# A change to a kernel

A Trainium2 kernel in raw Bass. Each change is traced through the code before it is run; then its result is given, and at the end why.

## The inputs

From the reference program:

~~~python
D_MODEL = 1024
BATCH = 1
SEQ = 128
DEPTH = 2
DEC_BATCH = 1
DEC_SEQ = 128
PAST_LEN = 128
GRID_W = 64
HD = 64
A_HEADS = 8
A_KV_HEADS = 2
A_GROUP = A_HEADS // A_KV_HEADS
WINDOW = 128
BLK = 128
B_HEADS = 4
B_HD = 64
C_HEADS = 8
C_NOPE = 64
C_ROPE = 32
C_V = 64
Q_LORA = 256
KV_LORA = 128
BRANCH_A = A_HEADS * HD
BRANCH_B = B_HEADS * 2 * B_HD
BRANCH_C = C_HEADS * C_V
IN_SPLITS = (A_HEADS * HD, A_KV_HEADS * HD, A_KV_HEADS * HD,
             B_HEADS * 2 * B_HD, B_HEADS * 2 * B_HD, B_HEADS * 2 * B_HD,
             Q_LORA, KV_LORA, C_ROPE, 3 * D_MODEL)
IN_COLS = sum(IN_SPLITS)
N_EXPERTS = 64
TOP_K = 6
N_GROUPS = 8
TOPK_GROUPS = 4
F_EXPERT = 256
F_SHARED = 256
ROUTED_SCALE = 2.5
QBLK = 128
ROPE_BASE = 10000.0
EPS = 1e-6
NEG = -1e30
kernel_name = "hybrid_diffusion_prefix_trunk_step"
~~~

The reference program's inputs, by name, type and shape:

~~~text
x_prompt: float32 [1, 128, 1024]
x_sample: float32 [1, 128, 1024]
cache_swa_k: float32 [1, 2, 128, 2, 64]
cache_swa_v: float32 [1, 2, 128, 2, 64]
cache_dif_k: float32 [1, 2, 128, 4, 2, 64]
cache_dif_v: float32 [1, 2, 128, 4, 128]
cache_mla_ckv: float32 [1, 2, 128, 128]
cache_mla_kpe: float32 [1, 2, 128, 32]
c: float32 [1, 1024]
c_ctx: float32 [1024]
w_mod: float32 [2, 1024, 6144]
b_mod: float32 [2, 6144]
norm_attn_pre: float32 [2, 1024]
norm_attn_post: float32 [2, 1024]
norm_ffn_pre: float32 [2, 1024]
norm_ffn_post: float32 [2, 1024]
w_in: float32 [2, 1024, 5792]
swa_sink: float32 [2, 8]
dif_lq1: float32 [2, 64]
dif_lk1: float32 [2, 64]
dif_lq2: float32 [2, 64]
dif_lk2: float32 [2, 64]
dif_subln: float32 [2, 128]
mla_q_norm: float32 [2, 256]
mla_w_uq: float32 [2, 256, 768]
mla_kv_norm: float32 [2, 128]
mla_w_ukv: float32 [2, 128, 1024]
w_branch_a: float32 [2, 512, 1024]
w_branch_b: float32 [2, 512, 1024]
w_branch_c: float32 [2, 512, 1024]
w_out: float32 [2, 1024, 1024]
router_w: float32 [2, 1024, 64]
router_bias: float32 [2, 64]
moe_w_gate: float32 [2, 64, 1024, 256]
moe_w_up: float32 [2, 64, 1024, 256]
moe_w_down: float32 [2, 64, 256, 1024]
shared_w_gate: float32 [2, 1024, 256]
shared_w_up: float32 [2, 1024, 256]
shared_w_down: float32 [2, 256, 1024]
~~~

## The kernel

This version passes the check below. Parts that the changes do not touch are left out, as marked.

~~~python
import math
from contextlib import ExitStack
import numpy as np
import concourse.bass as bass
from concourse import mybir
from concourse.bass import ds
F32 = mybir.dt.float32
I32 = mybir.dt.int32
BF16 = mybir.dt.bfloat16
U32 = mybir.dt.uint32
ALU = mybir.AluOpType
ACT = mybir.ActivationFunctionType
X = mybir.AxisListType.X
P = 128
D = 1024
KC = D // P
T = 256
DEPTH = 2
GRID_W = 64
ROPE_BASE = 10000.0
EPS = 1e-6
A_HEADS, A_KV, HD = 8, 2, 64
B_HEADS = 4
C_HEADS, C_NOPE, C_ROPE, C_V = 8, 64, 32, 64
C_QK = C_NOPE + C_ROPE
Q_LORA, KV_LORA = 256, 128
N_EXPERTS, N_GROUPS, TOP_K, TOPK_GROUPS, F_EXPERT = 64, 8, 6, 4, 256
ROUTED_SCALE = 2.5
CAP, LIGHT = 64, 32
SEG = 32
SEGMENTS = P // SEG
HALF = D // 2
BRANCH_BANKS = (0, 2, 6)
HALVES = (slice(0, HALF), slice(HALF, D))
FIXED = 4
HEAVY = (N_EXPERTS - FIXED) // 3
GROUPS = FIXED // 2 + HEAVY
SORTED = HEAVY * SEGMENTS
UNSEEN = 2 * T
QA, KA, VA = 0, 512, 640
QD, KD, VD = 768, 1280, 1792
QC, KVC, KPE, GL = 2304, 2560, 2688, 2720
RING_SLOTS = 12
# ... lines 44 to 50 stand in the diff
L_GL01, L_UQ, L_GL, L_BR, L_OUT, L_SH = 35, 37, 38, 48, 54, 58
PAR_ROWS = 68
SUMS = 16
ROOT_SCALE = -0.375
Z_JOBS, Z_QC, Z_KVC, Z_VD, Z_GL = 23, 7, 8, 9, 11
PREP_JOBS = 25
PREP_FROM_PE = (0, 1, 6, 7, 8, 9, 10, *range(13, PREP_JOBS))
NORMS = 2
UNITS = 18
VECTOR_STEPS = (264, 259)
PASS_STEPS = 6
TAIL_STEPS = 13
ATT = [(br, t, g) for br in "ABC" for t, n in ((0, 2), (1, 4)) for g in range(n)]
def expert_slot(g, part, e):
    if g < FIXED // 2:
        return 6 * g + 2 * part + e
    return 3 * FIXED + 9 * (g - FIXED // 2) + 3 * part + e
def segment_expert(g, i):
    return (0, 0, 1, 1)[i] if g < FIXED // 2 else (0, 0, 1, 2)[i]
def projections_out(job):
    return job + 1 + (job >= 2) + (job >= Z_KVC)
def rope_tables(dim, rows, first):
    half = dim // 4
    inv = (np.float32(ROPE_BASE) ** (-np.arange(half, dtype=np.float32) / np.float32(half))).astype(np.float32)
    tok = np.arange(P)
    pos = np.stack([tok // GRID_W, tok % GRID_W]).astype(np.float32)
    cos, sin = np.ones((P, P), np.float32), np.zeros((P, P), np.float32)
    for r in range(first, rows):
        j = (r - first) % dim
        axis, i = j // (2 * half), j % (2 * half)
        angle = pos[axis] * inv[i % half]
        cos[r], sin[r] = np.cos(angle), np.sin(angle) * (-1.0 if i < half else 1.0)
    return cos, sin
# ... lines 84 to 86 left out
def constants():
# ... lines 88 to 90 left out
    tables.append(np.tile(np.eye(N_EXPERTS, dtype=np.float32), (2, 1)))
# ... lines 92 to 96 left out
    expert = np.arange(P) % N_EXPERTS
    tables.append(np.stack([N_EXPERTS - 1 - expert, expert >= FIXED, expert, expert], axis=1).astype(np.float32))
    lam = [[0.8 - 0.6 * math.exp(-0.3 * l), 1.0 - (0.8 - 0.6 * math.exp(-0.3 * l))] for l in range(DEPTH)]
    return np.concatenate(tables, axis=1), np.array(lam, np.float32)
def hybrid_layers(nc, a, o):
    with ExitStack() as ctx:
        def sb(name, shape, dt=F32):
            return ctx.enter_context(nc.sbuf_tensor(name, shape, dt))
        def sem(name):
            return ctx.enter_context(nc.semaphore(name))
        PS = ctx.enter_context(nc.psum_tensor("PS", [P, 8, 512], F32))
        ring = sb("ring", [P, RING_SLOTS, 2048])
# ... lines 109 to 136 left out
        ranks = sb("ranks", [P, 2, FIXED])
# ... lines 138 to 141 left out
        region = sb("region", [P, 23936])
        def view(at, *dims):
            n = math.prod(dims)
            v = region[:, at:at + n]
            if len(dims) == 2:
                return v.rearrange("p (a b) -> p a b", a=dims[0])
            if len(dims) == 3:
                return v.rearrange("p (a b c) -> p a b c", a=dims[0], b=dims[1])
            return v
        gates = view(0, 24, T)
# ... lines 152 to 177 left out
        qcn = view(21760, 2, T)
        ckvT = view(22272, 384)
        state = view(22784, 800)
        od = view(22784, 2 * B_HEADS, P)
        od_sq = view(23808, P)
        merged = view(12288, KC, T)
        merge_t = view(22272, 2, T)
        rw = view(21760, KC, N_EXPERTS)
        postb = view(19456, 2, D)
        xn1 = view(8192, 2, D)
        xn2 = view(6144, 2, D)
        scaled = view(14336, 2, D)
        moe_scaled = view(6144, 2, D)
        h2x = view(3072, 2, D)
        gaten = view(5120, 2, N_EXPERTS)
        w_shared_down = view(8192, 2, D)
        hot = view(15552, 2, T)
        hotT = view(16064, 2, P)
        hotw = view(17152, 2, P)
        listT = view(22272, 2 * T)[0:N_EXPERTS]
        place = view(22784, SORTED)[0:N_EXPERTS]
        above = view(22864, N_EXPERTS)[0:N_EXPERTS]
        key_row, key_left = view(22928, N_EXPERTS), view(22992, N_EXPERTS)
        key_top = view(23056, 8)
        key_column, sort_rank = view(23064, 1)[0:N_EXPERTS], view(23065, 1)[0:N_EXPERTS]
        key_most, key_light = view(23066, 1), view(23067, 1)
        order_i = view(23072, SORTED).bitcast(I32)
        lists = view(23152, 2, 2, SORTED)
        zeros = view(23472, 320).bitcast(BF16)
        xe = view(12480, KC, P)
        hid_rows = view(13504, 2 * P)
        hid = view(13760, 2, P)
# ... lines 210 to 216 stand in the diff
        h2T = view(17408, KC, T)
        r_score, r_bias = view(2048, 2, N_EXPERTS), view(2176, 2, N_EXPERTS)
        r_top = view(2304, 2 * N_GROUPS, 8)
        r_gs, r_grep = view(2432, 2, 12), view(2456, 2, 12)
        r_g8, r_gm = view(2480, 2, 8), view(2496, 2, 8)
        r_mask, r_mrep = view(2512, 2, 66), view(2644, 2, 66)
        r_m8, r_sum = view(2776, 2, 8), view(2792, 2)
        r_np = view(2795, 1)
# ... lines 225 to 231 stand in the diff
            sem("params_in"), sem("weights_in"), sem("caches_in"), sem("lam_loaded"), sem("rw_in"))
        x_ready = sem("x_ready")
        start_tr, cond_exp, cond_ready = sem("start_tr"), sem("cond_exp"), sem("cond_ready")
        params_free, params_tr = sem("params_free"), sem("params_tr")
        mod_done, mod_staged, mod_tr, mod_read, mod_ready = (
            sem("mod_done"), sem("mod_staged"), sem("mod_tr"), sem("mod_read"), sem("mod_ready"))
        sq_ready, ssq_ready, ssq_read, lora_ready = (
            sem("sq_ready"), sem("ssq_ready"), sem("ssq_read"), sem("lora_ready"))
        x_in, post_in, post_sums, rows_out, postb_in = (
            sem("x_in"), sem("post_in"), sem("post_sums"), sem("rows_out"), sem("postb_in"))
        sum_done, xn_ready, xn_tr, h_act, h_dve = (
            sem("sum_done"), sem("xn_ready"), sem("xn_tr"), sem("h_act"), sem("h_dve"))
        z_done, z_ev = sem("z_done"), sem("z_ev")
        prep_done, prep_ev = sem("prep_done"), sem("prep_ev")
        sink_exp = sem("sink_exp")
        lam_dot, lam_exp = sem("lam_dot"), sem("lam_exp")
        scores_done, negm_ready, prob_exp, prob_ready, prob_tr, probT_ready, pv_done, o_ready = (
            sem("scores_done"), sem("negm_ready"), sem("prob_exp"), sem("prob_ready"), sem("prob_tr"),
            sem("probT_ready"), sem("pv_done"), sem("o_ready"))
        od_sum, od_scaled, od_tr, od_ready = sem("od_sum"), sem("od_scaled"), sem("od_tr"), sem("od_ready")
        branch_done, merged_ready = sem("branch_done"), sem("merged_ready")
        wout_done, x1_ready = sem("wout_done"), sem("x1_ready")
        parts_ready, logits_done = sem("parts_ready"), sem("logits_done")
        router_done, route_exp = sem("router_done"), sem("route_exp")
        htok_tr, htok_ready = sem("htok_tr"), sem("htok_ready")
        shid_tr, shid_ready = sem("shid_tr"), sem("shid_ready")
        shared_gu, shared_tanh, shared_hid = sem("shared_gu"), sem("shared_tanh"), sem("shared_hid")
        shared_in, shared_out, zeros_ready, statics_done, ranks_read = (
            sem("shared_in"), sem("shared_out"), sem("zeros_ready"), sem("statics_done"), sem("ranks_read"))
        sel_ready, gw_ready, npass_ready = sem("sel_ready"), sem("gw_ready"), sem("npass_ready")
        counts_done, ranksT_done, gatesT_done, listT_ready = sem("counts_done"), sem("ranksT_done"), sem("gatesT_done"), sem("listT_ready")
        place_ready, order_done, order_ready, lists_done, lists_ready = (
            sem("place_ready"), sem("order_done"), sem("order_ready"), sem("lists_done"), sem("lists_ready"))
        hotT_ready, hotw_ready, hot_tr = sem("hotT_ready"), sem("hotw_ready"), sem("hot_tr")
        xe_tr, xe_ready, gu_done, tanh_ready, hid_ready, hid_tr, hidT_ready, down_done, og_ready, hot_ready = (
            sem("xe_tr"), sem("xe_ready"), sem("gu_done"), sem("tanh_ready"), sem("hid_ready"), sem("hid_tr"),
            sem("hidT_ready"), sem("down_done"), sem("og_ready"), sem("hot_ready"))
        comb_half, comb_done = ([sem(f"{name}{t}") for t in range(2)] for name in ("comb_half", "comb_done"))
        vector_step = sem("vector_step")
        pass_step, expert_step, tail_step, start_step = (
            sem("pass_step"), sem("expert_step"), sem("tail_step"), sem("start_step"))
        state_out, taken = sem("state_out"), sem("taken")
        y_out = sem("y_out")
        block = ctx.enter_context(nc.Block())
        blocks, expert_blocks = a["blocks"], a["expert_blocks"]
        def at_layer(ap, l):
            return ap[ds(l, 1)]
        def slot_cols(n, width):
# ... lines 280 to 287 stand in the diff
        def _(sp):
# ... lines 289 to 306 stand in the diff
                def experts_pass(base, first=False):
                    for g in range(GROUPS):
                        if first and g == 1:
                            shared_weights()
                        if g < FIXED // 2:
                            experts = [l * N_EXPERTS + 2 * g + e for e in range(2)]
                        else:
                            if g == FIXED // 2:
                                sp.wait_ge(order_ready, l + 1)
                                apart(sp)
                            first = SEGMENTS * (g - FIXED // 2)
                            experts = [sp.value_load(order_i[0:1, first + c:first + c + 1], min_val=FIXED, max_val=N_EXPERTS - 1) + l * N_EXPERTS
# ... lines 319 to 332 stand in the diff
            for i, name in enumerate(("y_prompt", "y_prompt", "y_sample", "y_sample")):
                cols = slice(i % 2 * HALF, (i % 2 + 1) * HALF)
                sp.wait_ge(x_ready, DEPTH * 4 + i + 1)
                sp.dma_start(o[name][0][:, cols], xr[:, i // 2, cols]).then_inc(y_out, 16)
            sp.wait_ge(y_out, 64)
        @block.gpsimd
        def _(pool):
            crow = view(2048, D)
            pool.dma_start(ident, a["consts"][:, 0:P]).then_inc(consts_in, 16)
            pool.dma_start(crow[0:KC, 0:P], a["c_ctx"].rearrange("(k p) -> k p", p=P)).then_inc(start_in, 16)
            pool.dma_start(crow[KC:2 * KC, 0:P], a["c"].rearrange("o (k p) -> (o k) p", p=P)).then_inc(start_in, 16)
            pool.dma_start(xr[:, 0, :], a["x_prompt"][0]).then_inc(x_in, 16)
            pool.dma_start(xr[:, 1, :], a["x_sample"][0]).then_inc(x_in, 16)
            for l in range(DEPTH):
                pool.wait_ge(params_free, l + 1)
                apart(pool)
                r = 0
                for name, n in (("b_mod", 48), ("norm_attn_pre", 8), ("norm_ffn_pre", 8),
                                ("mla_q_norm", 2), ("mla_kv_norm", 1), ("dif_subln", 1)):
                    pool.dma_start(prow[r:r + n, :], at_layer(a[name], l).rearrange("o (k p) -> (o k) p", p=P)).then_inc(params_in, 16)
                    r += n
                if l == 0:
                    pool.wait_ge(start_tr, 1)
                    apart(pool)
                    pool.wait_ge(x_in, 32)
                    pool.sem_inc(x_ready, 4)
                pool.wait_ge(x_ready, (l + 1) * 4)
                apart(pool)
                pool.wait_ge(mod_staged, l * 3 + 1)
                apart(pool)
                pool.dma_start(st_kb, at_layer(a["cache_dif_k"][0], l).rearrange("o s h m d -> s (o h m d)")).then_inc(caches_in, 16)
                pool.dma_start(st_ka, at_layer(a["cache_swa_k"][0], l).rearrange("o s h d -> s (o h d)")).then_inc(caches_in, 16)
                pool.dma_start(st_ckv, at_layer(a["cache_mla_ckv"][0], l).rearrange("o s d -> s (o d)")).then_inc(caches_in, 16)
# ... lines 366 to 374 left out
                pool.dma_start(sink[:], at_layer(a["swa_sink"], l).broadcast_to([P, A_HEADS])).then_inc(lam_loaded, 16)
                pool.dma_start(rbias[:], at_layer(a["router_bias"], l).broadcast_to([P, N_EXPERTS])).then_inc(lam_loaded, 16)
                pool.dma_start(w_ukv.rearrange("p h n -> p (h n)"), at_layer(a["mla_w_ukv"], l).rearrange("o p n -> p (o n)")).then_inc(weights_in, 16)
                pool.dma_start(post_pack.rearrange("p k n -> p (k n)"), at_layer(a["post_pack"], l).rearrange("o p n -> p (o n)")).then_inc(post_in, 16)
                pool.wait_ge(z_ev, l * projections_out(Z_JOBS - 1) + projections_out(Z_VD + 1))
                apart(pool)
                pool.dma_start(at_layer(o["swa_v"][0], l).rearrange("o s h d -> s (o h d)"), vA[:, 0, :]).then_inc(state_out, 16)
                pool.dma_start(at_layer(o["dif_v"][0], l).rearrange("o s h d -> s (o h d)"), vB[:, 0, :]).then_inc(state_out, 16)
                pool.wait_ge(post_sums, l + 1)
                apart(pool)
                for g in range(MOD_BATCH):
                    pool.dma_start(post_rows[:, :, g * T:(g + 1) * T].rearrange("w t n -> t w n"), post_sb[32 * g:32 * g + 2]).then_inc(rows_out, 16)
                pool.wait_ge(prep_ev, l * PREP_JOBS + 14)
                apart(pool)
                pool.dma_start(at_layer(o["dif_k"][0], l).rearrange("o s h m d -> s (o h m d)"), state[:, 0:512]).then_inc(state_out, 16)
                pool.dma_start(at_layer(o["swa_k"][0], l).rearrange("o s h d -> s (o h d)"), state[:, 512:640]).then_inc(state_out, 16)
                pool.dma_start(at_layer(o["ckv"][0], l).rearrange("o s d -> s (o d)"), state[:, 640:768]).then_inc(state_out, 16)
                pool.dma_start(at_layer(o["kpe"][0], l).rearrange("o s d -> s (o d)"), state[:, 768:800]).then_inc(state_out, 16)
                pool.wait_ge(pv_done, l * UNITS + UNITS)
                apart(pool)
                pool.dma_start(rw.rearrange("p k n -> p (k n)"), at_layer(a["w_router"], l).rearrange("o p n -> p (o n)")).then_inc(rw_in, 16)
                def load_post(which):
                    for t in range(2):
                        pool.dma_start(postb[:, t, :], post_rows[which, t:t + 1, :].broadcast_to([P, D])).then_inc(postb_in, 16)
                pool.wait_ge(rows_out, (l + 1) * MOD_BATCH * 16)
                apart(pool)
                load_post(0)
                pool.wait_ge(x1_ready, (l + 1) * 4)
                apart(pool)
                load_post(1)
            pool.wait_ge(state_out, DEPTH * 6 * 16)
        @block.tensor
        def _(pe):
# ... lines 408 to 414 stand in the diff
            pe.wait_ge(cond_ready, 2)
            passes = pe.alloc_register("pe_passes")
# ... lines 417 to 428 stand in the diff
                        last = transpose(PS[:, bank + c // 4, (c % 4) * P:(c % 4 + 1) * P], src[:, t, c * P:(c + 1) * P])
                        if c == 0 and frees:
                            release(last, frees)
                        if c % 4 == 3:
                            last.then_inc(xn_tr, 1)
                def release(first, loads=1):
                    first.then_inc(ring_free, loads)
                MOD_BANK = (1, 5, 6)
                def mod_batch(batch, frees=0, steps=range(MOD_BATCH)):
                    group, half = divmod(batch, 2)
                    for b in steps:
                        arrived(L_MOD[batch] + b)
                        w = ring[:, (L_MOD[batch] + b) % RING_SLOTS, :].rearrange("p (k n) -> p k n", k=2)
                        for k in range(2 * b, 2 * b + 2):
                            for g in range(4):
                                last = pe.matmul(PS[32 * g:32 * g + 32, MOD_BANK[group], half * 256:half * 256 + 256], condT[:, k, :],
                                                 w[:, k % 2, 256 * g:256 * g + 256], start=(k == 0), stop=(k == KC - 1), skip_group_check=True)
                                if k == 0 and g == 0 and frees:
                                    release(last, frees)
                        if half == 0 or b < 3:
                            release(last)
                    if half and b == MOD_BATCH - 1:
                        last.then_inc(mod_done, 1)
                def mod_transposes(group, quarters, frees=0):
                    pe.wait_ge(mod_staged, l * 3 + group + 1)
                    for i, q_ in enumerate(quarters):
                        last = transpose(PS[:, MOD_BANK[group], q_ * P:(q_ + 1) * P], mod_rows[:, group, q_ * P:(q_ + 1) * P])
                        if i == 0 and frees:
                            release(last, frees)
                    last.then_inc(mod_tr, 1)
                mod_batch(0)
                if l == 0:
# ... lines 461 to 587 left out
                w = ring[:, L_UQ % RING_SLOTS, 0:2 * C_HEADS * C_QK].rearrange("p (k n) -> p k n", k=2)
# ... lines 589 to 611 left out
                def scores(u):
# ... lines 613 to 620 left out
                    for i in range(n):
# ... lines 622 to 626 left out
                        elif br == "B":
# ... lines 628 to 644 left out
                def weighted_values(u):
# ... lines 646 to 650 left out
                    for kt in range(t + 1):
                        for i in range(heads):
# ... lines 653 to 656 left out
                            elif br == "B":
# ... lines 658 to 671 left out
                def branch_part(j, n):
                    half, jj = divmod(j, 4)
                    b = BRANCH_BANKS[j % 3]
                    src, br = ((qA, 0), (qC, 2), (qB, 1))[n]
                    if n == 0 and j >= 3:
                        pe.wait_ge(merged_ready, l * KC + j - 2)
# ... lines 678 to 680 left out
                    for k in range(4):
                        last = pe.matmul(PS[:, b + n // 2, (n % 2) * T:(n % 2 + 1) * T], w[:, k, jj * P:(jj + 1) * P], src[:, k, :],
# ... lines 683 to 685 left out
                    if n == 2:
                        last.then_inc(branch_done, 1)
# ... lines 688 to 716 left out
                for t in range(2):
                    for half in range(2):
                        for k in range(KC):
                            if t == 0 and k % 4 == 0:
                                arrived(L_OUT + 2 * half + k // 4)
                            if t == 0 and half == 0:
                                pe.wait_ge(merged_ready, l * KC + k + 1)
# ... lines 724 to 754 left out
                def shared_gate_up(t, steps=range(KC)):
# ... lines 756 to 762 left out
                    if k == KC - 1:
                        last.then_inc(shared_gu, 1)
# ... lines 765 to 785 left out
                pe.matmul(PS[:, 7, 0:FIXED], ahead, sel[:, 0, 0:FIXED], start=True, stop=True, skip_group_check=True)
                pe.matmul(PS[:, 7, FIXED:2 * FIXED], ahead, sel[:, 1, 0:FIXED], start=True, stop=False, skip_group_check=True)
                pe.matmul(PS[:, 7, FIXED:2 * FIXED], ones, sel[:, 0, 0:FIXED], start=False, stop=True, skip_group_check=True).then_inc(statics_done, 1)
# ... lines 789 to 814 left out
                def gather(g, banks, ready, evicted=None):
                    pe.wait_ge(hotT_ready, ready)
                    for half in range(2):
                        if half and evicted is not None:
                            pe.wait_ge(og_ready, evicted)
                        for c in range(4):
                            for t in range(2):
                                k = 4 * half + c
                                last = pe.matmul(PS[:, banks[half], c * P:(c + 1) * P], h2x[:, t, k * P:(k + 1) * P], hotT[:, t, :],
                                                 start=(t == 0), stop=(t == 1), skip_group_check=True)
                                if g and half == 0 and c == 0 and t == 0:
                                    release(last, 2 if g - 1 < FIXED // 2 else 3)
                        last.then_inc(xe_tr, 1)
                def clear_sums(banks):
                    for bank in banks:
                        pe.matmul(PS[:, bank, :], zeros[:, 0:P], zeros[:, P:5 * P], start=True, stop=True, skip_group_check=True)
                gather(0, (4, 5), pe.snap(before_l * GROUPS) + (l + 1))
                sorted_order()
                shared_gate_up(1, range(5, KC))
                gates_across()
                shared_transposes(0)
                sorted_lists()
                pe.wait_ge(zeros_ready, l + 1)
                pe.wait_ge(ranks_read, l + 1)
                clear_sums((6, 7))
                pe.wait_ge(xe_ready, pe.snap(before_l * (2 * GROUPS)) + (2 * l + 2))
                clear_sums((4, 5))
                shared_transposes(1)
                pe.wait_ge(lists_ready, l + 1)
                npass = pe.alloc_register(f"pe_npass{l}")
                with pe.Fori(0, npass) as p:
                    q = pe.snap(before_l + p)
                    base = pe.snap(q * PASS_ROUNDS)
                    done = pe.snap(q * GROUPS)
                    halves_done = pe.snap(q * (2 * GROUPS))
                    def gate_up(g, halves=range(2)):
                        for k in (4 * half + c for half in halves for c in range(4)):
                            if k % 4 == 0:
                                pe.wait_ge(xe_ready, halves_done + (2 * l + 2 * g + k // 4 + 1))
                                for e in range(2 if g < FIXED // 2 else 3):
# ... lines 855 to 861 stand in the diff
                                    release(last, 2 if g < FIXED // 2 else 3)
                                if i == 0 and k == 0 and g:
                                    release(last, 2 if g - 1 < FIXED // 2 else 3)
                            if k == KC - 1:
                                last.then_inc(gu_done, 1)
                    def transpose_hidden(g):
                        pe.wait_ge(hid_ready, done + (g + 1))
                        for f in range(2):
                            last = transpose(PS[:, 0, f * P:(f + 1) * P], hid_rows[:, f * P:(f + 1) * P])
                        last.then_inc(hid_tr, 1)
                        pe.wait_ge(hotw_ready, done + (l + g + 1))
                        if g:
                            pe.wait_ge(og_ready, halves_done + (2 * g - 1))
                        for t in range(2):
                            last = transpose(PS[:, 2, t * P:(t + 1) * P], hotw[:, t, :])
                        last.then_inc(hot_tr, 1)
                    def down(g):
                        for e in range(2 if g < FIXED // 2 else 3):
                            arrived_expert(expert_slot(g, 2, e), base)
                        pe.wait_ge(hidT_ready, done + (g + 1))
                        pe.wait_ge(hot_ready, done + (g + 1))
                        if g:
                            pe.wait_ge(og_ready, halves_done + 2 * g)
                        for half in range(2):
                            if half:
# ... lines 887 to 893 stand in the diff
                    def combine(g):
                        for t in range(2):
                            for half in range(2):
                                pe.wait_ge(og_ready, halves_done + (2 * g + half + 1))
                                last = pe.matmul(PS[:, 4 + 2 * t + half, :], hot[:, g % 2, t * P:(t + 1) * P], og[:, half * HALF:(half + 1) * HALF],
                                                 start=False, stop=True, skip_group_check=True)
                                if g == GROUPS - 1:
                                    last.then_inc((comb_half, comb_done)[half][t], 1)
                    def shared_down(t, half):
                        if t == half == 0:
                            pe.wait_ge(shared_in, (l + 1) * 16)
                        for f in range(2):
                            last = pe.matmul(PS[:, 4 + 2 * t + half, :], shid[:, f, t * P:(t + 1) * P], w_shared_down[:, f, half * HALF:(half + 1) * HALF],
                                             start=False, stop=True, skip_group_check=True)
                        if t and half:
                            last.then_inc(shared_out, 1)
                    for g in range(GROUPS):
                        if g < GROUPS - 1:
                            gate_up(g)
                        else:
                            gate_up(g, (0,))
                            combine(g - 1)
                            gate_up(g, (1,))
                        if g == 0:
                            pe.wait_ge(shid_ready, l * 2 + 2)
                        gather(g + 1, (1, 3), done + (l + g + 2), halves_done + 2 * g if g else None)
                        transpose_hidden(g)
                        if 0 < g < GROUPS - 1:
                            combine(g - 1)
                        if 4 <= g < 8:
                            shared_down(*divmod(g - 4, 2))
                        if g == 8:
                            pe.wait_ge(npass_ready, l + 1)
                            apart(pe)
                            pe.reg_mov(npass, pe.value_load(npass_i[0:1, 0:1], min_val=1, max_val=4))
                        down(g)
                    combine(GROUPS - 1)
                pe.reg_add(passes, passes, npass)
        @block.scalar
        def _(act):
# ... lines 934 to 939 left out
            passes = act.alloc_register("act_passes")
            act.reg_mov(passes, 0)
            for l in range(DEPTH):
                before_l = act.snap(passes, min_val=0, max_val=8)
                def squares(dst, src):
                    act.activation(dst, src, ACT.Square).then_inc(sq_ready, 1)
                def sum_of_squares(i, src, junk):
                    act.activation(junk, src, ACT.Square, accum_out=sums[:, i:i + 1]).then_inc(sum_done, 1)
                def modulate(call, dst, t, b, scale, shift, n):
                    act.wait_ge(mod_ready, l * 2 + call + 1)
                    for c in range(n):
                        if c % 4 == 0:
                            act.wait_ge(xn_tr, l * 8 + (4 * call + 2 * t + c // 4 + 1))
                        act.activation(dst[:, c, t * P:(t + 1) * P], PS[:, b + c // 4, (c % 4) * P:(c % 4 + 1) * P], ACT.Identity,
# ... lines 954 to 966 left out
                act.wait_ge(xn_tr, l * 8 + 3)
# ... lines 968 to 994 left out
                def gate_tanh(g):
                    act.activation(gates[:, 2 * g:2 * g + 2, :], halves(projected(Z_GL + g)), ACT.Tanh, scale=0.5).then_inc(z_ev, 1)
# ... lines 997 to 1001 left out
                def exponentiate(u):
# ... lines 1003 to 1010 left out
                    for i in range(n):
                        m, j = divmod(i, n // 2)
                        src = PS[:, b + m, j * kn:(j + 1) * kn] if br == "B" else PS[:, b, i * kn:(i + 1) * kn]
                        act.activation(prob[:, u % 2, i * kn:(i + 1) * kn], src, ACT.Exp,
# ... lines 1015 to 1058 left out
                def shared_gate(t):
                    act.wait_ge(shared_gu, l * 2 + t + 1)
                    act.activation(sh_th[:, t, :], PS[:, 2 + t, 0:T], ACT.Tanh, scale=0.5).then_inc(shared_tanh, 1)
                def take_shared(t):
                    act.wait_ge(shid_tr, l * 2 + t + 1)
                    act.activation(shid[:, :, t * P:(t + 1) * P], PS[:, 2 + t, 0:2 * P].rearrange("p (f s) -> p f s", f=2), ACT.Copy).then_inc(shid_ready, 1)
# ... lines 1065 to 1083 left out
                def take_inputs(banks, base, first):
                    for half in range(2):
                        act.wait_ge(xe_tr, base + (first + half))
                        act.activation(xe[:, 4 * half:4 * half + 4, :].rearrange("p k s -> p (k s)"), bank(banks[half]), ACT.Copy).then_inc(xe_ready, 1)
                take_listT(ranksT_done, lambda v: v[:, P:3 * P])
                take_inputs((4, 5), act.snap(before_l * (2 * GROUPS)), 2 * l + 1)
# ... lines 1090 to 1094 left out
                with act.Fori(0, npass) as p:
                    q = act.snap(before_l + p)
                    done = act.snap(q * GROUPS)
                    halves_done = act.snap(q * (2 * GROUPS))
# ... lines 1099 to 1106 left out
                    def take_out(g):
                        for half in range(2):
                            act.wait_ge(down_done, halves_done + (2 * g + half + 1))
                            if half and g == GROUPS - 1:
                                act.sem_inc(ring_free, 3)
                            act.activation(og[:, half * HALF:(half + 1) * HALF], bank(2 + half), ACT.Copy).then_inc(og_ready, 1)
                    for g in range(GROUPS):
# ... lines 1114 to 1117 left out
                        if g == 8:
                            act.wait_ge(npass_ready, l + 1)
                            apart(act)
                            act.reg_mov(npass, act.value_load(npass_i[0:1, 0:1], min_val=1, max_val=4))
                ran = act.snap(npass, min_val=1, max_val=4)
                for t in range(2):
                    for half, cols in enumerate(HALVES):
                        act.wait_ge((comb_half, comb_done)[half][t], before_l + ran)
                        sum_of_squares(12 + 2 * t + half, bank(4 + 2 * t + half), xn1[:, t, cols])
                act.reg_add(passes, passes, npass)
        @block.vector
        def _(dve):
            ve = nc.vector
            class Chain:
                def __init__(self, semaphore, base):
                    self.semaphore, self.base, self.n = semaphore, base, 0
                def __call__(self, ins, own=False):
                    self.add(ins)
                    dve.wait_ge(self.semaphore, self.base + self.n)
# ... lines 1137 to 1148 left out
            dve.sem_inc(params_free, 1)
            passes = dve.alloc_register("dve_passes")
            dve.reg_mov(passes, 0)
            for l in range(DEPTH):
                before_l = dve.snap(passes, min_val=0, max_val=8)
# ... lines 1154 to 1156 left out
                def rstd(n, src, channels, scratch, eps=EPS):
                    var, y, t = scratch
                    dve.wait_ge(ssq_ready, l * NORMS + n + 1)
                    ve.tensor_scalar(var, src, 1.0 / channels, eps, ALU.mult, ALU.add).then_inc(ssq_read, 1)
# ... lines 1161 to 1195 left out
                def normalise_x(r, t, dst):
                    ve.tensor_scalar(dst[:, t, :], xr[:, t, :], r, ROOT_SCALE, ALU.mult, ALU.mult).then_inc(xn_ready, 1)
# ... lines 1198 to 1205 left out
                def modulate(call, dst, t, b, scale, shift):
                    dve.wait_ge(xn_tr, l * 8 + (4 * call + 2 * t + 2))
                    for c in range(4, KC):
                        ve.tensor_scalar(dst[:, c, t * P:(t + 1) * P], PS[:, b + 1, (c - 4) * P:(c - 3) * P], scale[:, c, t:t + 1],
# ... lines 1210 to 1221 left out
                def mod_add(group, halves):
                    dve.wait_ge(mod_tr, l * 3 + group + 1)
                    src = PS[:, (1, 5, 6)[group], :].rearrange("p (a b g r) -> p a g b r", a=2, b=2, g=4)
                    for a_ in halves:
                        m = 16 * group + 8 * a_
                        dst = modT[:, m:m + 8, :].rearrange("p (g b) t -> p g b t", b=2)
                        bias = parT[:, m:m + 8].rearrange("p (g b) -> p g b", b=2).unsqueeze(3).broadcast_to([P, 4, 2, 2])
                        ins = ve.tensor_tensor(dst, src[:, a_, :, :, 0:2], bias, ALU.add)
# ... lines 1230 to 1237 left out
                dve.wait_ge(xn_tr, l * 8 + 4)
# ... lines 1239 to 1242 left out
                def prep(i):
                    dve.wait_ge(prep_done, l * len(PREP_FROM_PE) + PREP_FROM_PE.index(i) + 1)
# ... lines 1245 to 1256 left out
                def rotate(dst, cos, sin, tmp, half):
                    step(ve.stream_shuffle(tmp, dst, partners(half)))
                    step(ve.tensor_tensor(tmp, tmp, sin, ALU.mult))
                    step(ve.tensor_tensor(dst, dst, cos, ALU.mult))
                    return ve.tensor_tensor(dst, dst, tmp, ALU.add)
# ... lines 1262 to 1264 left out
                def rotate_heads(i, dst, job):
                    projected(job)
                    rotate(dst[:, :, P:T], per_column(cst["cos_ab"], [P, 4, P], 1), per_column(cst["sin_ab"], [P, 4, P], 1), rope4, HD // 4).then_inc(prep_ev, 1)
# ... lines 1268 to 1354 left out
                def heads_out(u):
# ... lines 1356 to 1363 left out
                    elif t == 0:
# ... lines 1365 to 1384 left out
                def gated(out, gate, branch):
                    step(ve.scalar_tensor_tensor(out=out, in0=gate, scalar=1.0, in1=branch, op0=ALU.add, op1=ALU.mult))
                dve.wait_ge(z_ev, l * projections_out(Z_JOBS - 1) + projections_out(Z_GL + 11))
                for j in range(KC):
                    dve.wait_ge(branch_done, l * KC + j + 1)
                    b = BRANCH_BANKS[j % 3]
                    m = merged[:, j, :]
                    gated(m, gates[:, j, :], PS[:, b, 0:T])
                    gated(merge_t[:, 0, :], gates[:, 16 + j, :], PS[:, b, T:2 * T])
                    gated(merge_t[:, 1, :], gates[:, 8 + j, :], PS[:, b + 1, 0:T])
                    step(ve.tensor_tensor(m, m, merge_t[:, 0, :], ALU.add))
                    ve.tensor_tensor(m, m, merge_t[:, 1, :], ALU.add).then_inc(merged_ready, 1)
                    dve.wait_ge(merged_ready, l * KC + j + 1)
# ... lines 1398 to 1419 left out
                dve.wait_ge(vector_step, step.base + step.n)
# ... lines 1421 to 1424 left out
                dve.wait_ge(vector_step, step.base + step.n)
# ... lines 1426 to 1428 left out
                dve.wait_ge(vector_step, step.base + step.n)
# ... lines 1430 to 1436 left out
                dve.wait_ge(vector_step, step.base + step.n)
# ... lines 1438 to 1440 left out
                dve.wait_ge(vector_step, step.base + step.n)
                ve.tensor_scalar(sel[:], r_mrep[:, :, 0:N_EXPERTS], FAR / 2, None, ALU.is_ge).then_inc(sel_ready, 1)
                dve.wait_ge(sel_ready, l + 1)
                def hot_inputs(g):
                    if g < FIXED // 2:
# ... lines 1446 to 1448 left out
                    else:
                        here = [P, 2, SEGMENTS, SEG]
                        rows = slot_row.rearrange("p (s c) -> p s c", s=SEGMENTS).unsqueeze(1).broadcast_to(here)
                        j = SEGMENTS * (g - FIXED // 2)
                        of = lists[:, 0, :, j:j + SEGMENTS]
                    return ve.tensor_tensor(hotT.rearrange("p t (s c) -> p t s c", c=here[3]), rows, of.unsqueeze(3).broadcast_to(here), ALU.is_equal)
                def hot_weights(g):
                    if g < FIXED // 2:
                        here = [P, 2, 2, CAP]
                        of = gaten[:, :, 2 * g:2 * g + 2]
                    else:
                        here = [P, 2, SEGMENTS, SEG]
                        j = SEGMENTS * (g - FIXED // 2)
                        of = lists[:, 1, :, j:j + SEGMENTS]
# ... lines 1463 to 1466 left out
                ve.tensor_copy(ranks[:], PS[:, 7, 0:2 * FIXED].rearrange("p (t e) -> p t e", t=2)).then_inc(ranks_read, 1)
# ... lines 1468 to 1473 left out
                step(ve.tensor_scalar(above[:, 0:N_EXPERTS - FIXED], key_row[0:N_EXPERTS, FIXED:N_EXPERTS], key_column, None, ALU.is_gt))
                step(ve.reduce_sum(sort_rank, above[:, 0:N_EXPERTS - FIXED], X))
# ... lines 1476 to 1482 left out
                dve.wait_ge(hotT_ready, dve.snap(before_l * GROUPS) + (l + 1))
                hot_weights(0).then_inc(hotw_ready, 1)
                dve.wait_ge(order_done, l + 1)
                ve.tensor_copy(order_i[0:1, :], PS[0:1, 0, 80:80 + SORTED]).then_inc(order_ready, 1)
# ... lines 1487 to 1490 left out
                step(ve.max(key_top, key_row[:, FIXED:N_EXPERTS]), own=True)
                left = key_left[:, 0:N_EXPERTS - FIXED]
                step(ve.match_replace(out=left, in_to_replace=key_top, in_values=key_row[:, FIXED:N_EXPERTS], imm_value=-1.0), own=True)
# ... lines 1494 to 1505 left out
                dve.sem_inc(params_free, 1)
                assert step.n == VECTOR_STEPS[l], step.n
                with dve.Fori(0, npass) as p:
                    q = dve.snap(before_l + p)
                    done = dve.snap(q * GROUPS)
                    halves_done = dve.snap(q * (2 * GROUPS))
                    pstep = Chain(pass_step, q * PASS_STEPS)
                    def hidden(g):
# ... lines 1514 to 1521 left out
                    for g in range(GROUPS):
# ... lines 1523 to 1527 left out
                        hidden(g)
# ... lines 1529 to 1532 left out
                        if g == 8:
                            dve.wait_ge(shared_out, q + 1)
                            pstep(ve.memset(shid, 0.0))
                            dve.wait_ge(npass_ready, l + 1)
                            apart(dve)
                            dve.reg_mov(npass, dve.value_load(npass_i[0:1, 0:1], min_val=1, max_val=4))
# ... lines 1539 to 1544 left out
                dve.reg_add(passes, passes, npass)
# ... lines 1546 to 1557 left out
def pack_blocks(w):
    out = np.zeros((DEPTH, LOADS, P, 2048), np.float32)
# ... lines 1560 to 1606 left out
def kernel(**inputs):
# ... lines 1608 to 1615 left out
    arrays["blocks"], arrays["expert_blocks"] = pack_blocks(weights), pack_experts(weights)
# ... lines 1617 to 1624 left out
~~~

## The check

Each version is built for the chip and then run in the instruction-level simulator with its race detector on. The run must end, and the outputs must be finite and agree with the reference within bounds. A version can fail by a data race, a semaphore race, a deadlock, NaN or inf, wrong values, a read of memory that it has not written, or a refusal by the build. The simulator fills memory that was never written with NaN and refuses most reads of bytes that still belong to an earlier tile.

## Change 1, to the kernel above

~~~diff
--- before.py
+++ after.py
@@ -44,7 +44,8 @@
 LOADS = 60
 EXPERT_LOADS = 3 * N_EXPERTS
 ROUNDS = LOADS // RING_SLOTS
-PASS_ROUNDS = EXPERT_LOADS // RING_SLOTS
+HOMES = (0, 1, 2, 3, 4, 5, 6, 7, 8, 9, "branch", "gates", "normed", "hidden", 10, 11)
+PASS_ROUNDS = EXPERT_LOADS // len(HOMES)
 MOD_BATCH = 4
 L_MOD = (0, 4, 10, 16, 22, 29)
 L_QA, L_KVA, L_QD, L_KD, L_QC, L_KVK, L_VD = (8, 9), 14, (15, 20), (21, 26), 27, 28, (33, 34)
@@ -210,7 +211,7 @@
         th = view(14016, 2 * P)
         act_g = view(14272, 2 * P)
         og = view(14528, D)
-        shid = view(0, 2, T)
+        shid = view(2176, 2, T)
         sh_th = view(5248, 2, T)
         sh_rows = view(16384, 2, T)
         partials = view(16896, 2, P)
@@ -225,7 +226,7 @@
         def norm_scratch(at, n):
             return [region[:, at + i * n:at + (i + 1) * n] for i in range(3)]
         ring_in = [sem(f"ring_in{i}") for i in range(RING_SLOTS)]
-        expert_in = [sem(f"expert_in{i}") for i in range(RING_SLOTS)]
+        expert_in = [sem(f"expert_in{i}") for i in range(len(HOMES))]
         ring_free = sem("ring_free")
         start_in, consts_in, tables_in = sem("start_in"), sem("consts_in"), sem("tables_in")
         params_in, weights_in, caches_in, lam_loaded, rw_in = (
@@ -280,8 +281,10 @@
             return ring[:, n % RING_SLOTS, 0:KC * width].rearrange("p (k n) -> p k n", k=KC)
         def wide(n):
             return ring[:, n % RING_SLOTS, :].rearrange("p (k n) -> p k n", k=4)
-        def down_slot(n):
-            return ring[:, n % RING_SLOTS, :].rearrange("p (f n) -> p f n", f=2)
+        dead = {"gates": view(0, 2048), "normed": view(6144, 2048), "branch": view(10240, 2048), "hidden": view(17408, 2048)}
+        def home(n):
+            at = HOMES[n % len(HOMES)]
+            return dead[at] if at in dead else ring[:, at, :]
         def apart(engine):
             engine.sem_inc(taken, 1)
         @block.sync
@@ -289,18 +292,30 @@
             passes = sp.alloc_register("sp_passes")
             sp.reg_mov(passes, 0)
             for l in range(DEPTH):
-                rounds = sp.snap(l * ROUNDS + sp.snap(passes, min_val=0, max_val=8) * PASS_ROUNDS)
-                def load(n, dst, src, base=rounds):
-                    sp.wait_ge(ring_free, (base + n // RING_SLOTS) * RING_SLOTS + n % RING_SLOTS + 1)
-                    sp.dma_start(dst, src).then_inc(ring_in[n % RING_SLOTS], 16)
+                loaded = sp.snap(l * LOADS + sp.snap(passes, min_val=0, max_val=8) * EXPERT_LOADS)
                 def load_block(n):
-                    load(n, ring[:, n % RING_SLOTS, :], blocks[ds(l, 1), n].rearrange("o p w -> p (o w)"))
+                    if n >= RING_SLOTS:
+                        sp.wait_ge(ring_free, loaded + (n - RING_SLOTS + 1))
+                    elif l:
+                        sp.wait_ge(ring_free, loaded + (HOMES.index(n) - len(HOMES) + 1))
+                    sp.dma_start(ring[:, n % RING_SLOTS, :], blocks[ds(l, 1), n].rearrange("o p w -> p (o w)")).then_inc(ring_in[n % RING_SLOTS], 16)
                 for n in range(LOADS):
                     load_block(n)
-                def load_expert(n, expert, part, base):
-                    slot = n % RING_SLOTS
-                    sp.wait_ge(ring_free, (base + n // RING_SLOTS) * RING_SLOTS + slot + 1)
-                    sp.dma_start(ring[:, slot, :], expert_blocks[ds(expert, 1), part].rearrange("o p w -> p (o w)")).then_inc(expert_in[slot], 16)
+                def load_expert(n, expert, part, base, first):
+                    at = HOMES[n % len(HOMES)]
+                    if not first or n >= len(HOMES):
+                        sp.wait_ge(ring_free, base + (n - len(HOMES) + 1))
+                    elif at == "branch":
+                        sp.wait_ge(branch_done, (l + 1) * KC)
+                    elif at == "gates":
+                        sp.wait_ge(merged_ready, (l + 1) * KC)
+                    elif at == "normed":
+                        sp.wait_ge(xn_tr, (l + 1) * 8)
+                    elif at == "hidden":
+                        sp.wait_ge(shared_gu, (l + 1) * 2)
+                    else:
+                        sp.wait_ge(ring_free, base + (at - RING_SLOTS + 1))
+                    sp.dma_start(home(n), expert_blocks[ds(expert, 1), part].rearrange("o p w -> p (o w)")).then_inc(expert_in[n % len(HOMES)], 16)
                 def shared_weights():
                     sp.wait_ge(branch_done, (l + 1) * KC)
                     sp.dma_start(w_shared_down.rearrange("p f n -> p (f n)"), a["shared_down"][ds(l, 1)].rearrange("o p n -> p (o n)")).then_inc(shared_in, 16)
@@ -319,14 +334,14 @@
                                        for c in (0, 2, 3)]
                         for part in range(3):
                             for e, expert in enumerate(experts):
-                                load_expert(expert_slot(g, part, e), expert, part, base)
-                experts_pass(rounds + ROUNDS, first=True)
+                                load_expert(expert_slot(g, part, e), expert, part, base, first)
+                experts_pass(loaded + LOADS, first=True)
                 sp.wait_ge(npass_ready, l + 1)
                 apart(sp)
                 npass = sp.value_load(npass_i[0:1, 0:1], min_val=1, max_val=4)
                 with sp.If(npass > 1):
                     with sp.Fori(1, npass) as p:
-                        experts_pass(rounds + ROUNDS + p * PASS_ROUNDS)
+                        experts_pass(loaded + LOADS + p * EXPERT_LOADS)
                     sp.nop()
                 sp.reg_add(passes, passes, npass)
                 sp.nop()
@@ -408,7 +423,6 @@
             crow = view(2048, D)
             def transpose(out, in_, n=P):
                 return pe.transpose(out, in_, ident[0:n, 0:n])
-            pe.sem_inc(ring_free, RING_SLOTS)
             pe.wait_ge(consts_in, 16)
             pe.wait_ge(start_in, 32)
             transpose(PS[:, 4, 0:2 * KC], crow[0:2 * KC, 0:P], 2 * KC).then_inc(start_tr, 1)
@@ -417,12 +431,11 @@
             pe.reg_mov(passes, 0)
             for l in range(DEPTH):
                 before_l = pe.snap(passes, min_val=0, max_val=8)
-                rounds = pe.snap(l * ROUNDS + before_l * PASS_ROUNDS)
                 def arrived(n):
                     pe.wait_ge(ring_in[n % RING_SLOTS], (l * ROUNDS + n // RING_SLOTS + 1) * 16)
                 def arrived_expert(n, base):
-                    count = base + (n // RING_SLOTS + 1)
-                    pe.wait_ge(expert_in[n % RING_SLOTS], count * 16)
+                    count = base + (n // len(HOMES) + 1)
+                    pe.wait_ge(expert_in[n % len(HOMES)], count * 16)
                 def normalised(call, t, src, bank, frees=0):
                     pe.wait_ge(xn_ready, l * 4 + (2 * call + t + 1))
                     for c in range(KC):
@@ -855,7 +868,7 @@
                                     arrived_expert(expert_slot(g, k // 4, e), base)
                             for i in range(SEGMENTS):
                                 n = expert_slot(g, k // 4, segment_expert(g, i))
-                                w = ring[:, n % RING_SLOTS, :].rearrange("p (k c) -> p k c", k=4)
+                                w = home(n).rearrange("p (k c) -> p k c", k=4)
                                 last = pe.matmul(PS[i * SEG:(i + 1) * SEG, 0, :], xe[:, k, i * SEG:(i + 1) * SEG], w[:, k % 4, :],
                                                  start=(k == 0), stop=(k == KC - 1), skip_group_check=True)
                                 if i == 0 and k == 4:
@@ -887,7 +900,7 @@
                                 pe.wait_ge(xe_ready, halves_done + (2 * l + 2 * g + 4))
                             for f in range(2):
                                 for i in range(SEGMENTS):
-                                    w = down_slot(expert_slot(g, 2, segment_expert(g, i)))
+                                    w = home(expert_slot(g, 2, segment_expert(g, i))).rearrange("p (f n) -> p f n", f=2)
                                     last = pe.matmul(PS[i * SEG:(i + 1) * SEG, 2 + half, :], hid[:, f, i * SEG:(i + 1) * SEG],
                                                      w[:, f, half * HALF:(half + 1) * HALF], start=(f == 0), stop=(f == 1), skip_group_check=True)
                             last.then_inc(down_done, 1)
~~~

### Trace

1. The hunks in order.
- Constants: `HOMES` holds 16 places: ring slots 0..9, "branch", "gates", "normed", "hidden", then 10 and 11. `PASS_ROUNDS` becomes 192/16 = 12.
- `shid` moves from region 0 to 2176..2688.
- `expert_in` grows from 12 to 16 semaphores.
- `down_slot` is replaced by `home(n)`, whose four dead areas are 0..2048, 6144..8192, 10240..12288 and 17408..19456.
- SP: `load_block` and `load_expert` have new `ring_free` thresholds. `load_expert` takes a new argument `first`.
- The call inside `experts_pass` passes `first`, and the base counts loads rather than rounds.
- PE: the initial `sem_inc(ring_free, RING_SLOTS)` goes, `arrived_expert` counts by 16, and gate/up and down read `home(n)`.

2. Do the block thresholds still hold without the initial 12? Formerly block n waited for n+1 with 12 given in advance, which means n-11 releases. Now n=12 waits `loaded + 1` and n=59 waits `loaded + 48`. Both agree. In layer 1, block 0 follows expert load 176 of the last pass, whose release is the 177th of 192, or loaded-15. `HOMES.index(0) - 16 + 1` is -15. Block 10 has index 14 and gives -1, block 11 gives 0. These are right.

3. Are expert arrivals counted correctly? Each home gets 192/16 = 12 loads a pass. `base = q * PASS_ROUNDS` = 12q, and load n waits `(12q + n//16 + 1) * 16` on its own home's semaphore. For n=0, q=0 it is 16. For n=191 it is 12*16. Reuse of a home waits for the release of load n-16, so two loads never share a semaphore in flight. No fault in the counts.

4. Do releases come in load order? In group 2 the slots are 12..14 (gate/up first half), 15..17, 18..20 (down). PE releases 3 at k=4, 3 at the next k=0 or the gather, and 3 for down afterwards. In `gate_up` and `gather`, the printed order is part 0, then the down part of the former group at the proper points; the last three come from ACT's `sem_inc(ring_free, 3)`. Groups 0 and 1 release in twos. Totals: 2*6 + 20*9 = 192.

5. Is the moved `shid` safe? It now covers 2176..2688, over `r_bias`, `r_top`, `r_gs`, `r_g8`, `r_gm`, most of `r_mask` and the first 44 columns of `r_mrep`. The last printed reader is `ve.tensor_scalar(sel[:], r_mrep...)`, which increments `sel_ready`. `take_shared(0)` needs `shid_tr`, from `shared_transposes(0)`, which PE issues after matmuls on `sel` and after `gates_across`. `h2x` starts at 3072 and `r_np` lies at 2795, both clear. The gates home ends at 2048, so it does not touch `shid` or `r_score`. The move looks sound, though some wait lines for the gate weights are left out.

6. The first lap in dead areas, groups 0 and 1. The caller passes `first=True`. Load 0 waits base-11, which is block 48's release. Load 9 waits base-2, block 57's. Load 10 ("branch") waits `branch_done` of all 8 columns, which follows the PE reads of the branch outputs. Load 11 ("gates") waits `merged_ready` of all 8, after the DVE's reads of `gates`. Those two have the intended guards.

7. Does `first` keep its value for group 2? In `experts_pass` the else branch contains `first = SEGMENTS * (g - FIXED // 2)`. That assigns the same name as the parameter. In the old code the only use of the flag was `if first and g == 1`, before any overwrite. Now `load_expert(..., base, first)` reads it after. At g=2, first = 4 * 0 = 0. At g=3 it is 4, and there n >= 21.

So at g=2 in the first pass, `if not first or n >= len(HOMES)` is true for n = 12..15:
- n=12, "normed": waits `ring_free >= base - 3`, instead of `xn_tr`.
- n=13, "hidden": waits `ring_free >= base - 2`, instead of `shared_gu >= (l+1)*2`.
- n=14, slot 10: base-1, identical to the intended base + 10 - 11.
- n=15, slot 11: base+0, identical too.

For g>=3, n>=16 takes the first branch whatever the flag. Only 12 and 13 lose their guards.

8. Is load 12 still ordered by something else? Before it SP executes `sp.wait_ge(order_ready, l + 1)`. DVE increments it after `order_done` from PE's `sorted_order()`. The Trainium skill says matmuls complete in program order, and the eight `xn_tr` increments belong to the normalised transposes that feed h2T, earlier on PE. So the 6144 area has been read by then; load 12 closes through `order_ready`.

9. Is load 13 ordered the same way? Its destination 17408..19456 is exactly `h2T = view(17408, KC, T)`. The guard `shared_gu` marks the end of `shared_gate_up`, incremented at `k == KC - 1`. PE's order is printed:
`gather(0, ...)`, `sorted_order()`, `shared_gate_up(1, range(5, KC))`.
So `order_done` comes before steps k = 5, 6, 7 of token tile 1. DVE then does `ve.tensor_copy(order_i...)` and `order_ready`; SP loads three experts, issues load 12, then load 13. The other wait, base-2, means 58 of 60 blocks released, namely 0..57. Blocks 58 and 59 are those of `L_SH = 58`, the shared gate/up weights, so this value does not need any shared matmul to be finished.

10. Could an earlier SP wait cover it? Loads 0..11 need at most base-2, `branch_done` and `merged_ready`; `shared_weights` waits `branch_done`. None lies after the shared gate/up. On DVE, the printed lines just before `order_ready` are the wait on `hotT_ready`, `hot_weights(0)` and `order_done`. Lines 1476 to 1482 are left out, as is the body of `shared_gate_up`; a DVE wait there on tile 1's shared tanh would be able to order this. PE's placement of k=5..7 after `sorted_order` as filler argues against it.

11. What does the overlap look like? The DMA writes columns 17408..19456 on all partitions. PE reads `h2T[:, 5..7, ...]` at 18688..19456 as an operand of the last shared matmuls. Nothing printed orders that read before the write. The next wait, load 14's base-1, comes after load 13 was issued. This occurs in layer 0 already.

12. Other places. Later passes send `first=False`, and load n<16 waits base + n - 15, the release of the previous pass's load in that home, correctly. The w view `home(n).rearrange("p (k c) -> p k c", k=4)` is 2048 wide for both kinds. Four more semaphores are taken, of the 256 on the core, of which some are reserved. No block or refusal arises.

13. Weighing: the counts, the moved `shid` and the layer wrap hold. The overwritten `first` strips load 13 of its `shared_gu` wait, leaving the expert DMA unordered with PE's last reads of `h2T`. No deadlock comes from it, since the substituted waits are weaker. The race detector should report a data race before any value comparison.

Verdict before the run: it fails with a data race (chance of passing: 6 in 100).

### Result

The version failed with a data race.

~~~text
RaceCondition: Single-core race (core 0)
WRITE(region) without proper synchronization with prior op READ(region) which is PE instruction #1033, but this WRITE is only synchronized with PE instructions through #1032. The current op is SDMA packets on HWDGE queue of SP (qSPDynamicHW) engines 0,1,2,3,4,5,6,7,8,9,10,11,12,13,14,15 (#74 on engine 0).
Prior Instruction I-10337 :  PE Matmult out=[dt.float32@PS_set+1536:[[4096, 128], [1, 512]]] in=[dt.float32@ring_set+23040:[[24576, 128], [1, 512]], dt.float32@region_set+18816:[[23936, 128], [1, 128]]] start_tensor_calc=False stop_tensor_calc=False tile_size=(128, 128) tile_position=(0, 0) 
Current Instruction I-347 :  SP DMACopy out=[dt.float32@region_set+17408:[[23936, 128], [1, 2048]], R64[SP_bcreg0_lo:SP_bcreg0_hi]] in=[dt.float32@in_expert_blocks_set:R[SP_tmp_345][[2048, 128], [1, 2048]], R64[SP_bcreg0_lo:SP_bcreg0_hi]] queue=qSPDynamicHW mode=Copy oob_is_err=True cce_op=AluOpType.bypass single_packet=False ant_dge_precooked=True  update:S[expert_in13]+=16
~~~

## Trying a fix

Steps 7 and 9 found this fault. The read at `region_set+18816` by PE #1033 is `h2T[:, 5, P:T]`, in token tile 1; the racing SP write at 17408 is load 13, through `expert_in13`. The patch must keep the flag alive, so the column offset takes another name.

~~~diff
--- before.py
+++ after.py
@@ -330,6 +330,6 @@
                                 sp.wait_ge(order_ready, l + 1)
                                 apart(sp)
-                            first = SEGMENTS * (g - FIXED // 2)
-                            experts = [sp.value_load(order_i[0:1, first + c:first + c + 1], min_val=FIXED, max_val=N_EXPERTS - 1) + l * N_EXPERTS
+                            j = SEGMENTS * (g - FIXED // 2)
+                            experts = [sp.value_load(order_i[0:1, j + c:j + c + 1], min_val=FIXED, max_val=N_EXPERTS - 1) + l * N_EXPERTS
                                        for c in (0, 2, 3)]
                         for part in range(3):
~~~

With `first` still True at g=2, load 12 waits for `xn_tr` and load 13 for both `shared_gu` increments, which follow the reads of `h2T`. Loads 14 and 15 keep the same counts. No deadlock should follow, since the shared matmuls use blocks 58 and 59, already issued, and no expert load. The remaining risk is a hidden race in the four dead areas or on the moved `shid`, whose other users partly stand in left-out lines. Chance of passing: 86 in 100.

The patched version passed the check.

The pass bears out that the guard which load 13 now executes closes the race, and no fault showed behind it (load 12 was ordered already, by `order_ready`); the patched version was not run on a chip. The patch cures the fault: one name changes and every part of the change stays. It holds load 13, and with it the loads that SP issues after it, until the last shared matmuls are done; for load 13 that overlap was the race. No other printed place rebinds the flag.

## Why change 1 failed

A Python parameter is an ordinary local name, so an assignment in the body replaces it for every later read, in all further rounds of the loop. By the Trainium skill, engines synchronise only through semaphores, and unsynced access to the same memory is a real hazard. Before the change the flag mattered only at g=1, and expert loads landed only in the ring, under `ring_free`. A chip could give the last shared matmuls expert weights; whether it would each time is not run.

The trace in hindsight. Steps 7 and 9 decided it, and the runs bear both out.

Step 5 is false in "most of `r_mask`": that view is 2512 to 2644, all 132 columns inside 2176 to 2688. It also omits `r_grep` at 2456, covered too; neither alters its finding.

Step 4 garbles the release order. From g=1 on, `gate_up(g)` releases the down part of group g-1 at k=0, before part 0 of group g at k=4, and `gather(g + 1, ...)` then releases part 1. That is still load order, so its conclusion holds.

Step 8 is wrong that all eight `xn_tr` increments of a layer feed `h2T`. The waits `l * 8 + (4 * call + ...)` give four to each of two calls, and only the second call is the one before the experts. Its conclusion about load 12 does not depend on this.

The doubt of step 10, resting on left-out DVE lines and a guess from PE's placement, is settled: nothing ordered the read. The closing of load 12 in step 8 agrees with the checker, which stopped at load 13 and let load 12 pass before it. The other counts, 192 releases and base-11, base-3, base-2 included, recompute.

To carry over. When a change makes an existing flag choose waits, look for an assignment to the same name between the flag's entry and its new use, above all inside a loop. Then work out which guard each load really executes and what its last reader still has to do.
